# A change to a kernel

A Trainium2 kernel in raw Bass. Each change is traced through the code before it is run; then its result is given, and at the end why.

## The inputs

From the reference program:

~~~python
D_MODEL = 1024
BATCH = 1
SEQ = 256
DEPTH = 1
N_MIXERS = 4
RMS_EPS = 1e-6
N_MOD = 6
SB_HEADS = 16
SB_HEAD_DIM = D_MODEL // SB_HEADS
SB_QBLOCK = 128
GLA_HEADS = 4
GLA_DK = D_MODEL // (2 * GLA_HEADS)
GLA_DV = D_MODEL // GLA_HEADS
GLA_GATE_RANK = 16
GLA_GATE_TAU = 16.0
GLA_CHUNK = 64
GLA_IN = 2 * GLA_HEADS * GLA_DK + 2 * GLA_HEADS * GLA_DV + GLA_GATE_RANK
CONV_WIDTH = 3
DIL_PATTERNS = ((128, 1), (512, 4), (2048, 16))
DIL_GROUPS = len(DIL_PATTERNS)
DIL_HEADS = 8
DIL_HEAD_DIM = 64
DIL_QBLOCK = 128
MOE_GROUPS = 4
MOE_PER_GROUP = 8
MOE_EXPERTS = MOE_GROUPS * MOE_PER_GROUP
MOE_TOPK = 2
MOE_D_FF = D_MODEL // 2
MOE_BLOCK = 128
N_SB = (DEPTH + 3) // N_MIXERS
N_GLA = (DEPTH + 2) // N_MIXERS
N_CONV = (DEPTH + 1) // N_MIXERS
N_DIL = DEPTH // N_MIXERS
CHUNK = 64
M_HEADS = 4
M_HEAD_DIM = D_MODEL // M_HEADS
M_WIDTH = M_HEADS * M_HEAD_DIM
CONV_K = 4
SGU_BLOCK = 128
SGU_GROUPS = 4
SGU_WIDTH = D_MODEL
SGU_GROUP_DIM = SGU_WIDTH // SGU_GROUPS
def setup_inputs(seed=0):
    out = dict(first_inputs(seed))
    for name, value in second_inputs(seed + 1).items():
        if name != "x":
            out[name + "_2"] = value
    return out
def setup_inputs(seed=0):
    import zlib
    import numpy as np
    out = dict(_drawn_inputs(seed))
    spreads = {}
    factors = {'ada_b': 3.695,
     'norm_g': 4.145,
     'moe_b_grp': 8.0,
     'moe_b_exp': 8.0,
     'mlstm_conv_b_2': 8.0,
     'mlstm_b_igate_2': 200.0,
     'mlstm_head_norm_g_2': 4.508,
     'sgu_norm_g_2': 4.004,
     'sgu_norm_b_2': 30.099,
     'ffn2_norm_g_2': 3.111}
    for name, (base, spread) in spreads.items():
        noise = np.random.default_rng([zlib.crc32(name.encode()), seed]).standard_normal(out[name].shape)
        drawn = base * np.exp(spread * noise) if base else spread * noise
        out[name] = __import__('jax').numpy.asarray(drawn.astype(out[name].dtype))
    for name, factor in factors.items():
        out[name] = (out[name] * factor).astype(out[name].dtype)
    return out
~~~

## The kernel

This version passes the check below. Parts that the changes do not touch are left out, as marked.

~~~python
from contextlib import ExitStack
import concourse.bass as bass
from concourse import mybir
FP32 = mybir.dt.float32
INT32 = mybir.dt.int32
F32R = mybir.dt.float32r
ALU = mybir.AluOpType
ACT = mybir.ActivationFunctionType
AX = mybir.AxisListType.X
P = 128
D = 1024
T = 256
NT = T // P
KD = D // P
NB = 512
RMS_EPS = 1e-6
LN_EPS = 1e-5
HEADS, DH = 16, 64
BLK = 3 * P
GROUPS, EXPERTS, FF_E = 4, 32, 512
CAP = 32
EG = P // CAP
NEG = EXPERTS // EG
# ... lines 24 to 27 left out
MH, MD = 4, 256
# ... lines 29 to 36 left out
class BankPlan:
    def __init__(self):
        self.uses, self.emptied, self.filled, self.turn = {}, [0] * 8, [0] * 8, 0
    def use(self, name, bank=None, fills=1):
        if bank is None:
            bank = self.turn % 8
            self.turn += 1
        self.uses[name] = (bank, self.emptied[bank], self.filled[bank])
        self.emptied[bank] += 1
        self.filled[bank] += fills
def plan_banks():
    plan = BankPlan()
    def transposes(j):
        for tt in range(NT):
            for half in range(2):
                plan.use(("T", j, tt, half))
    for j in range(5):
        if j < 4:
            plan.use(("ada", j))
        if j:
            plan.use(("mod", j - 1))
    transposes(0)
    for u in range(4):
        for i in range(2):
            plan.use(("qk", u, i))
    for u in range(2):
        for tt in range(NT):
            plan.use(("v", u, tt))
    for h in range(HEADS + 2 * SKEW):
        if h < HEADS:
# ... lines 67 to 75 stand in the diff
        for tt in range(NT):
# ... lines 77 to 82 stand in the diff
        for j in range(FF // 256):
            plan.use(("gate", n, j), bank=2 * (j % 2))
            plan.use(("up", n, j), bank=2 * (j % 2) + 1)
        for i in range(4):
            plan.use(("down", n, i), bank=4 + i)
    transposes(2)
    plan.use(("cols",))
    ffn(0)
    plan.turn = 0
    transposes(3)
    plan.use(("if",))
    for u in range(4):
        for i in range(2):
            plan.use(("cq", u, i))
        if u == 0:
            plan.use(("B",))
        if u == 2:
            plan.use(("uT",))
        if u == 3:
            plan.use(("Mbc", 0))
            plan.use(("Mbc", 1))
            plan.use(("Mt",))
            plan.use(("ws",))
    for u in range(2):
        for tt in range(NT):
            plan.use(("mv", u, tt))
    for u in range(4):
        for tt in range(NT):
            plan.use(("mz", u, tt))
        plan.use(("s", u))
    for u in range(2):
        for h in (2 * u, 2 * u + 1):
            for tt in range(NT):
                plan.use(("num", h, tt))
        for tt in range(NT):
            plan.use(("mo", u, tt))
    for u in range(2):
        for tt in range(NT):
            plan.use(("mgm", u, tt))
    for tt in range(NT):
        for half in range(2):
            plan.use(("sv", tt, half))
    for u in range(2):
        for tt in range(NT):
            plan.use(("mgs", u, tt))
    transposes(4)
    for u in range(2):
        for tt in range(NT):
            plan.use(("mout", u, tt))
    transposes(5)
    ffn(1)
    return plan.uses
# ... lines 135 to 145 left out
def build_program(nc, x_in, c_in, ada_w, ada_b, norm_g, final_g, sb_w_in, sb_w_out, moe_w_grp, moe_b_grp,
                  moe_w_exp, moe_b_exp, moe_w_gate, moe_w_up, moe_w_down, ffn1_norm_g, ffn1_w_in, ffn1_w_out,
                  mix_norm_g, w_mix_in, conv_w, conv_b, b_igate, b_fgate, head_g, sgu_g, sgu_b, sgu_w_s,
                  sgu_b_s, w_mix_out, ffn2_norm_g, ffn2_w_in, ffn2_w_out, final2_g, out):
    uses = plan_banks()
    ctx = ExitStack()
    with ctx:
        def place(name, offset, shape, dt=FP32):
# ... lines 154 to 156 left out
            assert offset + size <= REST_END, name
            return nc.alloc_sbuf_tensor_at(name, [shape[0], size], dt, offset=BASE + 4 * offset), size
        def sb(name, shape, dt=FP32):
            t, size = place(name, at[0], shape, dt)
            at[0] += -(-size // 8) * 8
            assert at[0] <= REST, (name, at)
            return shaped(t[:], shape[1:])
# ... lines 164 to 169 left out
        def area(name, offset, *sizes, dt=FP32):
            return shaped(place(name, offset, [P, *sizes], dt)[0][:], sizes)
# ... lines 172 to 174 left out
        TAIL, TAIL_END, REST, REST_END = RING_B * SLOT, RING_A * SLOT, 32792, 53192
        at = [TAIL_END]
        x = sb("x", [P, NT, D])
        hn_at = at[0]
        hn = sb("hn", [P, NT, D])
        gain0 = sb("gain0", [P, D])
        gain1 = sb("gain1", [P, D])
        ident = sb("ident", [P, P])
        neg_ge = sb("neg_ge", [P, P])
        neg_ones = sb("neg_ones", [P, P])
        ones = sb("ones", [P, P])
        lt = sb("lt", [P, P])
        le = sb("le", [P, P])
        pick = sb("pick", [MH, MH, P])
        iota = sb("iota", [P, EXPERTS])
        iotam = sb("iotam", [P, EXPERTS])
        ccol = sb("ccol", [P, 2, KD])
        ss = sb("ss", [P, 7, NT])
        eps = sb("eps", [P, 2])
        rs = sb("rs", [P, 7, NT])
        wr = sb("wr", [P, KD, GROUPS + EXPERTS])
# ... lines 196 to 205 stand in the diff
        ring = area("ring", 0, TAIL_END)
        hT = area("hT", REST, KD, T)
        oT = hT
        modb = area("modb", REST + 2048, 6, D)
        qkT = area("qkT", REST + 8192, 2 * KD, T)
        vtok = area("vtok", REST + 12288, NT, D)
        att_az = area("att_az", REST + 14336, 4, BLK)
        att_sp = area("att_sp", REST + 15872, 4, BLK)
        att_a = area("att_a", REST + 17408, 4, BLK)
        crep = area("crep", REST + 18944, KD, CAP)
        early_at = [REST + 14336, REST + 2048 + 2 * D]
        ewh = [area(f"ewh{i}", early_at[i], HALF, dt=F32R) for i in range(2)]
        ewl = [area(f"el{i}", early_at[i] + HALF, HALF, dt=F32R) for i in range(2)]
# ... lines 219 to 224 stand in the diff
        m_wT = area("m_wT", REST + 9728, NT, P)
        m_sg = area("m_sg", REST + 9984, FF_E)
        m_h = area("m_h", REST + 10496, FF_E)
        m_hT = area("m_hT", REST + 11008, KF_E, P)
        m_y = area("m_y", REST + 11520, D)
# ... lines 230 to 236 left out
        assert TAIL + 6 * HALF <= TAIL_END
        actTh = area("actTh", REST, NF, T, dt=F32R)
        actTl = area("actTl", REST + 5632, NF, T, dt=F32R)
        sil = area("sil", REST + 11264, 2, NB)
        prod = area("prod", REST + 12288, 2, NB)
        mqkT = area("mqkT", REST, 2 * KD, T)
        sig_o = area("sig_o", REST, NT, D)
        sig_gm = area("sig_gm", REST + 2048, NT, D)
        conv = area("conv", REST + 4096, 2, NB)
        sdec = area("sdec", REST + 4096, 2, BLK)
        vx = area("vx", REST + 5120, NT, MH, MD + 1)
        zu = area("zu", REST + 7176, NT, D)
        wrows = area("wrows", REST + 7176, SG, P)
        zv = area("zv", REST + 9224, NT, D)
        decay = area("decay", REST + 11272, MH, BLK)
        wsT = area("wsT", REST + 12808, SG, P)
        gain_sg = area("gain_sg", REST + 13320, D)
        gain_sb = area("gain_sb", REST + 14344, D)
        wifh = area("wifh", REST + 15368, KD, 2 * MH, dt=F32R)
        wifl = area("wifl", REST + 15432, KD, 2 * MH, dt=F32R)
        small = area("small", REST + 15496, 800)
        mT = small[0:MH, 536:536 + T]
        assert REST + 15496 + 800 <= HOLE
# ... lines 260 to 275 left out
        x_in_s, c_in_s, ada_b_s, rt_s, colrow_s, ws_s, if_s, gsg_s, out_s = (sem(n) for n in (
            "x_landed", "c_landed", "ada_b_landed", "router_landed", "colrows_landed", "ws_landed", "if_landed",
            "gain_sg_landed", "out_stored"))
        gain_in = [sem(f"gain_landed{i}") for i in range(8)]
        part_s = sem("ada_part")
        hTh_s = sem("hT_high")
        ada_b2_s = sem("ada_b_rest_landed")
# ... lines 283 to 292 left out
        dve_s, act_s, pool_s = sem("dve_steps"), sem("act_steps"), sem("pool_steps")
# ... lines 294 to 313 left out
        def await_unit_used(eng, unit):
            kind, u = unit
            if kind == "qkv":
                eng.wait_ge(early_l, 2 * (u + 1))
            else:
                await_full(eng, {"ada": ("ada", u), "out": ("out", u, 1)}[kind])
# ... lines 320 to 328 left out
        def filled(ins, name):
            ins.then_inc(bank_full[uses[name][0]], 1)
        def await_full(eng, name, nth=1):
            b, _, f = uses[name]
            eng.wait_ge(bank_full[b], f + nth)
            return psum[:, b, :]
        def emptied(ins, name):
            ins.then_inc(bank_free[uses[name][0]], 1)
        def await_copied(eng, name):
# ... lines 338 to 344 stand in the diff
                    "gm": 6 * D + 2 * MH, "gs": 7 * D + 2 * MH}
        mix_units = [("q", 0), ("q", 1), ("k", 0), ("k", 1), ("v", 0), ("v", 1), ("z", 2), ("z", 3),
                     ("z", 0), ("z", 1), ("o", 0), ("o", 1), ("gm", 0), ("gm", 1), ("gs", 0), ("gs", 1)]
        n_in, n_out = FF // 256, -(-NF // 4)
        units_b = [("in", 0, j) for j in range(n_in)] + [("down", 0, j) for j in range(n_out)]
# ... lines 350 to 411 left out
        mixin_v = w_mix_in[0].rearrange("(k p) n -> p k n", p=P)
# ... lines 413 to 422 left out
        def _(sp):
            def load_k(slot, view, cols, landed):
                dst = by_k(slot)
                for a in range(2):
                    sp.dma_start(dst[:, 4 * a:4 * a + 4, :], view[:, 4 * a:4 * a + 4, cols:cols + NB])\
                      .then_inc(landed, 16)
            for n, (kind, j) in enumerate(units_a):
                if n >= RING_A:
                    await_unit_used(sp, units_a[n - RING_A])
                view = {"ada": ada_v, "qkv": sbin_v, "out": sbout_v}[kind]
                load_k(slot_a(n), view, j * NB, wa_in[n % RING_A])
            def expert_units(first, g, it, S, landed):
                for u in range(UNITS_PER_GROUP):
                    n = first + u
                    if S is main and isinstance(it, int) and u < RING_A:
                        await_unit_used(sp, units_a[NA - RING_A + u])
# ... lines 439 to 466 left out
            for n, unit in enumerate(units_b):
# ... lines 468 to 486 left out
                elif unit[0] == "mix":
                    load_k(dst, mixin_v, mix_cols[unit[1]] + NB * unit[2], s)
                else:
                    load_k(dst, mixout_v, NB * unit[1], s)
        @block.gpsimd
        def _(pool):
            chain = Chain(pool, pool_s)
            g = nc.gpsimd
            for t, v in ((ident, 0.0), (neg_ge, -1.0), (lt, 1.0), (le, 1.0), (pick, 0.0), (strip, 0.0)):
                last = chain.step(g.memset(t, v))
            g.memset(neg_ones, -1.0).then_inc(consts, 1)
            g.memset(ones, 1.0).then_inc(consts, 1)
# ... lines 499 to 509 left out
            g.affine_select(out=pick, in_=pick, compare_op=ALU.not_equal, fill=1.0, base=0,
                            pattern=[[-1, MH], [0, P]], channel_multiplier=1).then_inc(consts, 1)
            for e in range(EG):
                chain.link(g.affine_select(out=strip, in_=strip, compare_op=ALU.not_equal, fill=1.0, base=-CAP * e,
                                           pattern=[[0, P]], channel_multiplier=1))
            g.iota(iota, pattern=[[1, EXPERTS]], base=0, channel_multiplier=0,
                   allow_small_or_imprecise_dtypes=True).then_inc(consts, 1)
            g.iota(iotam, pattern=[[1, EXPERTS]], base=-64, channel_multiplier=0,
# ... lines 518 to 523 left out
            for h in range(HEADS + SKEW):
                if h < HEADS:
# ... lines 526 to 534 left out
            for h in range(MH):
# ... lines 536 to 539 left out
            pool.wait_ge(gain_in[5], 16)
            for tt in range(NT):
                for u in range(2):
                    await_copied(pool, ("mo", u, tt))
                g.tensor_tensor(out=sig_o[:, tt, :], in0=sig_o[:, tt, :], in1=gain1, op=ALU.mult).then_inc(gg_s, 1)
            for u in range(2):
                sl = slice(NB * u, NB * u + NB)
                for tt in range(NT):
                    pool.wait_ge(gg_s, tt + 1)
                    await_copied(pool, ("mgm", u, tt))
# ... lines 550 to 552 left out
        def _(act):
            a = nc.scalar
            chain = Chain(act, act_s)
            def row(v):
                return v.partition_broadcast(P)
            act.dma_start(ccol[:, 0, :], c_in[0].rearrange("(p k) -> p k", k=KD)).then_inc(c_in_s, 16)
            act.dma_start(x, x_in[0].rearrange("(t p) d -> p t d", p=P)).then_inc(x_in_s, 16)
            modb_row = modb.rearrange("p a d -> p (a d)")[0:1, :]
            act.dma_start(modb_row[:, 0:2 * D], ada_b[0:1, 0:2 * D]).then_inc(ada_b_s, 16)
            act.dma_start(gain0, row(norm_g[0, 0])).then_inc(gain_in[0], 16)
            act.wait_ge(c_in_s, 16)
            a.activation(ccol[:, 1, :], ccol[:, 0, :], ACT.Silu).then_inc(c_silu, 1)
            def squares(i, tiles=range(NT)):
# ... lines 566 to 569 left out
                for tt in tiles:
                    if 1 <= i <= 3:
                        act.wait_ge(x_ready, NT * (i - 1) + tt + 1)
                    elif i:
                        await_copied(act, {4: ("down", 0, 2 * tt + 1), 5: ("mout", 1, tt), 6: ("down", 1, 2 * tt + 1)}[i])
                    a.activation(hn[:, tt, :], x[:, tt, :], ACT.Square, scale=D ** -0.5, accum_out=ss[:, i, tt:tt + 1])\
# ... lines 576 to 581 left out
                act.wait_ge(var_ready, n + 1)
                a.activation(var, var, ACT.Sqrt, bias=eps[:, 1:2]).then_inc(inv_ready, 1)
            def transposed(j):
                for half in range(2):
                    b = await_full(act, ("T", j, 0, half))
                    emptied(a.activation(hT[:, 4 * half:4 * half + 4, 0:P], by_k(b, 4), ACT.Copy),
# ... lines 588 to 605 stand in the diff
                if h >= 2:
                    await_early_used(act, h - 2)
                a.activation(early_half(h, ewh), early_raw(h), ACT.Copy).then_inc(early_h, 1)
            early_high(0)
            early_high(1)
            for tt in range(NT):
                for half in range(2):
                    b = await_full(act, ("T", 0, tt, half))
                    a.activation(ehTh[:, 4 * half:4 * half + 4, P * tt:P * tt + P], by_k(b, 4), ACT.Copy)\
# ... lines 615 to 620 stand in the diff
                emptied(a.activation(qkT[:, 4 * u:4 * u + 2, :], by_k(b, 2), ACT.Copy,
                                     scale=DH ** -0.5 if u < 2 else 1.0), ("qk", u, 0))
                early_high(2 * u + 3)
            early_high(10)
            early_high(11)
            await_early_used(act, 11)
            act.dma_start(modb_row[:, 2 * D:], ada_b[0:1, 2 * D:]).then_inc(ada_b2_s, 16)
            a.preload_act_table_set("natural_log_exp_and_others")
            for h in range(HEADS + SKEW + 1):
                if h < HEADS:
# ... lines 631 to 637 left out
                if h >= SKEW + 1:
                    g = h - SKEW - 1
                    await_copied(act, ("z", g))
# ... lines 641 to 646 left out
            act.dma_start(gain1, row(ffn1_norm_g[0])).then_inc(gain_in[3], 16)
# ... lines 648 to 651 left out
            a.activation(route[:, 64:128], route[:, 64:128], ACT.Exp).then_inc(r_exp, 1)
            def expert_copies(it, S):
                act.wait_ge(S.x_full, it + 1)
                a.activation(m_xT[:, 0:4, :], by_k(psum[:, 0, :], 4), ACT.Copy).then_inc(S.xa, 1)
                await_units(act, S, it, KD)
# ... lines 657 to 662 stand in the diff
            act.wait_ge(r_done, 1)
            longest = act.value_load(maxcount, min_val=0, max_val=T)
            with act.If(longest > CAP):
                with act.Fori(0, ROUNDS - 1) as r:
                    with act.If(longest > (r + 1) * CAP):
# ... lines 668 to 672 left out
            def split_to(limit):
                while given[0] < min(limit, len(halves)):
# ... lines 675 to 683 left out
                    if units_b[n] == ("down", units_b[n][1], n_out - 1):
                        assert NF - 4 * (n_out - 1) == 2
                    a.activation(dst, src, ACT.Copy).then_inc(split_h, 1)
# ... lines 687 to 692 left out
            def high_of_hT():
                for tt in range(NT):
                    for half in range(2):
                        b = await_full(act, ("T", turn[0], tt, half))
                        a.activation(hTh[:, 4 * half:4 * half + 4, P * tt:P * tt + P], by_k(b, 4), ACT.Copy)\
# ... lines 698 to 700 left out
            def ffn(n):
                def silu(j):
# ... lines 703 to 705 left out
                    emptied(a.activation(sil[:, j % 2, :], b, ACT.Silu), ("gate", n, j))
                def high(j):
                    act.wait_ge(prod_s, n * n_in + j + 1)
                    a.activation(actTh[:, 2 * j:2 * j + 2, :], by_k(prod[:, j % 2, :], 2), ACT.Copy)\
# ... lines 710 to 721 left out
            act.dma_start(gain0, row(mix_norm_g[0])).then_inc(gain_in[4], 16)
            high_of_hT()
            b = await_full(act, ("cols",))
            emptied(a.activation(cols, b[:, 0:84], ACT.Copy), ("cols",))
            act.wait_ge(if_s, 48)
            a.activation(wifh, wif, ACT.Copy).then_inc(wif_s, 1)
            act.dma_start(gain1, row(head_g[0])).then_inc(gain_in[5], 16)
# ... lines 729 to 732 left out
            act.dma_start(gain_sg, row(sgu_g[0])).then_inc(gsg_s, 16)
            act.dma_start(gain_sb, row(sgu_b[0])).then_inc(gsg_s, 16)
            act.dma_start(gain0, row(ffn2_norm_g[0])).then_inc(gain_in[6], 16)
# ... lines 736 to 752 left out
            def qk_silu(n):
                await_copied(act, ("cq", n // 2, n % 2))
# ... lines 755 to 763 left out
            def decays():
                for i in range(2):
                    await_copied(act, ("Mbc", i))
                    for h in (2 * i, 2 * i + 1):
                        a.activation(decay[:, h, :], decay[:, h, :], ACT.Exp, scale=-1.0).then_inc(d_s, 1)
                await_copied(act, ("Mt",))
                a.activation(small[:, 160:168], small[:, 160:168], ACT.Exp, scale=-1.0).then_inc(em_s, 1)
            def copies(name, u, dst, func, tiles=(0, 1)):
                for tt in tiles:
                    b = await_full(act, (name, u, tt))
                    emptied(a.activation(dst(tt), b, func), (name, u, tt))
            def part(t, u):
                return lambda tt: t[:, tt, NB * u:NB * u + NB]
            def spatial_weights():
                b = await_full(act, ("ws",))
                emptied(a.activation(wsT, by_k(b, 4), ACT.Copy), ("ws",))
            def v_copy(u):
                b = await_full(act, ("mv", u, 0))
                emptied(a.activation(vx[:, 0, 2 * u:2 * u + 2, 0:MD], by_k(b, 2), ACT.Copy), ("mv", u, 0))
            def heads(u):
                for h in (2 * u, 2 * u + 1):
                    for tt in range(NT):
                        b = await_full(act, ("num", h, tt))
                        a.activation(hm[:, tt, MD * h:MD * h + MD], b[:, 0:MD], ACT.Copy)
                        emptied(a.activation(small[:, 432 + 2 * h + tt:433 + 2 * h + tt], b[:, MD:MD + 1], ACT.Copy),
# ... lines 789 to 808 left out
            act.dma_start(gain1, row(final2_g)).then_inc(gain_in[7], 16)
# ... lines 810 to 820 left out
        def _(dve):
# ... lines 822 to 824 left out
            def norm(i, gain, shift=None, dst=hn, ready=None, tiles=range(NT)):
                for tt in tiles:
                    dve.wait_ge(rs_ready, NT * i + tt + 1)
                    link(v.reciprocal(rs[:, i, tt:tt + 1], rs[:, i, tt:tt + 1]))
                    ins = v.scalar_tensor_tensor(dst[:, tt, :], x[:, tt, :], rs[:, i, tt:tt + 1], gain,
                                                 ALU.mult, ALU.mult)
                    if shift is not None:
                        link(ins)
                        ins = v.tensor_tensor(dst[:, tt, :], dst[:, tt, :], shift, ALU.add)
                    ins.then_inc(hn_ready if ready is None else ready, 1)
            def transposed(j):
                for half in range(2):
                    b = await_full(dve, ("T", j, 1, half))
                    emptied(v.tensor_copy(hT[:, 4 * half:4 * half + 4, P:T], by_k(b, 4)), ("T", j, 1, half))
            dve.wait_ge(c_silu, 1)
            v.tensor_copy(crep, ccol[:, 1, :].unsqueeze(2).to_broadcast([P, KD, CAP])).then_inc(c_rep, 1)
            def ada_part(j):
                b = await_full(dve, ("ada", j))
                if j >= 2:
                    await_full(dve, ("mod", j - 2))
                emptied(v.tensor_copy(adp[:, j % 2, :], b), ("ada", j))
                await_copied(dve, ("ada", j))
                r = adp[0:1, j % 2, :]
                v.tensor_tensor(r, r, modb[0:1, j // 2, NB * (j % 2):NB * (j % 2) + NB], ALU.add).then_inc(part_s, 1)
            def ada_sum(j):
                b = await_full(dve, ("mod", j))
                emptied(v.tensor_copy(modb[:, j // 2, NB * (j % 2):NB * (j % 2) + NB], b), ("mod", j))
            dve.wait_ge(ada_b_s, 16)
            for j in range(5):
                if j < 4:
                    ada_part(j)
                if j:
                    ada_sum(j - 1)
            await_copied(dve, ("mod", 3))
            dve.wait_ge(gain_in[0], 16)
            link(v.scalar_tensor_tensor(modb[:, 1, :], modb[:, 1, :], 1.0, gain0, ALU.add, ALU.mult))
            norm(0, modb[:, 1, :], modb[:, 0, :])
            await_full(dve, ("T", 0, 1, 1))
            for tt in range(NT):
                for half in range(2):
# ... lines 865 to 867 left out
                    emptied(v.tensor_tensor(ehTl[sl], by_k(b, 4), ehTh[sl].bitcast(FP32), ALU.subtract),
# ... lines 869 to 875 left out
            for u in range(4):
                early_rest(2 * u + 2)
                b = await_full(dve, ("qk", u, 1))
                emptied(v.tensor_scalar(qkT[:, 4 * u + 2:4 * u + 4, :], by_k(b, 2),
                                        DH ** -0.5 if u < 2 else 1.0, None, ALU.mult), ("qk", u, 1))
                early_rest(2 * u + 3)
            for u in range(2):
                if u == 0:
                    early_rest(10)
                for tt in range(NT):
                    b = await_full(dve, ("v", u, tt))
                    emptied(v.tensor_copy(vtok[:, tt, NB * u:NB * u + NB], b), ("v", u, tt))
                if u == 0:
                    early_rest(11)
            dve.wait_ge(ada_b2_s, 16)
# ... lines 891 to 897 left out
            for h in range(HEADS + 2 * SKEW + 2):
                if 1 <= h <= HEADS:
                    softplus_head(h - 1)
                if SKEW + 1 <= h <= HEADS + SKEW:
                    g = h - SKEW - 1
                    b = await_full(dve, ("z", g), 2)
# ... lines 904 to 919 stand in the diff
                for tt in range(NT):
                    b = await_full(dve, ("out", u, tt))
                    step = adp[:, tt, :]
                    ins = v.tensor_tensor(step, b, modb[:, 2, NB * u:NB * u + NB], ALU.mult)
                    emptied(ins, ("out", u, tt))
                    await_copied(dve, ("out", u, tt))
                    part = x[:, tt, NB * u:NB * u + NB]
                    ins = v.tensor_tensor(part, part, step, ALU.add)
                    if u == 1:
                        ins.then_inc(x_ready, 1)
                        norm(1, modb[:, 4, :], modb[:, 3, :], tiles=[tt])
# ... lines 931 to 937 left out
            gl_e = rt(0, NT, GROUPS)
            ex = rt(64, NT, EXPERTS)
            logit = rt(128, NT, 36)
            gl, el = logit[:, :, 0:GROUPS], logit[:, :, GROUPS:]
            ohg, t4, negm = rt(208, NT, GROUPS), rt(216, NT, GROUPS), rt(224, NT, GROUPS)
            one_of = rt(240, NT, EXPERTS)
            pm, t32 = rt(304, NT, EXPERTS), rt(368, NT, EXPERTS)
            oh1, oh2, chosen = rt(432, NT, EXPERTS), rt(496, NT, EXPERTS), rt(560, NT, EXPERTS)
# ... lines 946 to 949 left out
            def wide8(s):
                return s.unsqueeze(3).to_broadcast([P, NT, GROUPS, EXPERTS // GROUPS])
            def by_group(s):
                return s.rearrange("p a (g e) -> p a g e", g=GROUPS)
            dve.wait_ge(rt_s, 64)
            b = await_full(dve, ("router", 0))
            ins = v.tensor_tensor(logit, b[:, 0:P].rearrange("p (a n) -> p a n", a=NT)[:, :, 0:36],
                                  rbias.unsqueeze(1).to_broadcast([P, NT, 36]), ALU.add)
            emptied(ins, ("router", 0))
            await_copied(dve, ("router", 0))
# ... lines 960 to 966 left out
            first_max(ohg, gl, gmax, GROUPS, t4)
            v.tensor_tensor(gl_e, gl, wide(gmax, GROUPS), ALU.subtract).then_inc(r_diff, 1)
# ... lines 969 to 972 left out
            v.tensor_tensor(ex, t32, wide(emax, EXPERTS), ALU.subtract).then_inc(r_diff, 1)
# ... lines 974 to 978 left out
            link(v.tensor_tensor(one_of, ex, wide(esum, EXPERTS), ALU.mult))
            link(v.tensor_tensor(by_group(pm), by_group(one_of), wide8(t4), ALU.add))
            first_max(oh1, pm, p1, EXPERTS, t32)
            link(v.scalar_tensor_tensor(pm, oh1, -4.0, pm, ALU.mult, ALU.add))
            first_max(oh2, pm, p2, EXPERTS, t32)
# ... lines 984 to 989 left out
            link(v.tensor_tensor(gw, oh1, wide(p1, EXPERTS), ALU.mult))
            link(v.tensor_tensor(t32, oh2, wide(p2, EXPERTS), ALU.mult))
            link(v.tensor_tensor(gw, gw, t32, ALU.add))
            b = await_full(dve, ("router", 1))
# ... lines 994 to 996 left out
            ins = v.scalar_tensor_tensor(posm, b[:, 0:64].rearrange("p (a n) -> p a n", a=NT), 1.0, chosen,
                                         ALU.add, ALU.mult)
            emptied(ins, ("router", 1))
            await_copied(dve, ("router", 1))
            link(v.tensor_scalar(posm, posm, -1.0, None, ALU.add))
            def expert_steps(g, it, S, steps):
# ... lines 1003 to 1007 left out
                v.tensor_tensor(m_sel, slots, per_slot(posm), ALU.is_equal).then_inc(S.steps, 1)
                dve.wait_ge(S.steps, steps)
                v.tensor_tensor(m_wsel, m_sel, per_slot(gw), ALU.mult).then_inc(S.sel, 1)
# ... lines 1011 to 1016 left out
                for half in range(2):
                    sl = slice(NB * half, NB * half + NB)
                    v.tensor_tensor(m_y[:, sl], psum[:, 6 + half, :], modb[:, 5, sl], ALU.mult).then_inc(S.y, 1)
                dve.wait_ge(S.c_full, it + 1)
                for tt in range(NT):
                    for half in range(2):
                        part = x[:, tt, NB * half:NB * half + NB]
# ... lines 1024 to 1029 stand in the diff
            longest = dve.value_load(maxcount, min_val=0, max_val=T)
            with dve.If(longest > CAP):
                dve.sem_inc(over.acc, 1)
                with dve.Fori(0, ROUNDS - 1) as r:
                    with dve.If(longest > (r + 1) * CAP):
                        v.tensor_scalar(posm, posm, float(-CAP), None, ALU.add).then_inc(over.steps, 1)
# ... lines 1036 to 1039 left out
            dve.sem_inc(x_ready, NT)
            dve.wait_ge(gain_in[2], 16)
# ... lines 1042 to 1055 left out
            def rest_of_hT():
                for tt in range(NT):
                    for half in range(2):
# ... lines 1059 to 1062 left out
                        emptied(v.tensor_tensor(hTl[sl], by_k(b, 4), hTh[sl].bitcast(FP32), ALU.subtract), name)
                turn[0] += 1
            def ffn(n):
                def product(j):
                    await_copied(dve, ("gate", n, j))
# ... lines 1068 to 1070 left out
                    emptied(v.tensor_tensor(prod[:, j % 2, :], sil[:, j % 2, :], b, ALU.mult), ("up", n, j))
                    await_copied(dve, ("up", n, j))
                    dve.sem_inc(prod_s, 1)
# ... lines 1074 to 1084 left out
            def down(n, tt):
                for half in range(2):
                    name = ("down", n, 2 * tt + half)
                    b = await_full(dve, name)
                    part = x[:, tt, NB * half:NB * half + NB]
                    emptied(v.scalar_tensor_tensor(part, b, 0.5, part, ALU.mult, ALU.add), name)
            norm(2, gain0, dst=x, ready=x_ready)
            dve.wait_ge(gain_in[3], 16)
            norm(3, gain1)
# ... lines 1094 to 1096 left out
            v.tensor_tensor(wifl, wif, wifh.bitcast(FP32), ALU.subtract).then_inc(wif_s, 1)
            ffn(0)
            dve.wait_ge(gain_in[4], 16)
# ... lines 1100 to 1110 left out
            uT = small[0:MH, 168:168 + T]
            mix0 = at_b["mix", "q", 0]
            def gates_in():
                dve.wait_ge(if_s, 48)
                b = await_full(dve, ("if",))
                ins = v.tensor_tensor(gates, b[:, 0:16].rearrange("p (a n) -> p a n", a=NT),
                                      gbias.unsqueeze(1).to_broadcast([P, NT, 2 * MH]), ALU.add)
                emptied(ins, ("if",))
                await_copied(dve, ("if",))
                v.scalar_tensor_tensor(fabs3, gates[:, :, MH:], -1.0, gates[:, :, MH:], ALU.mult, ALU.max)\
                 .then_inc(zf_s, 1)
                dve.wait_ge(fl_s, 1)
                v.scalar_tensor_tensor(lf, gates[:, :, MH:], 0.0, fabs3, ALU.min, ALU.subtract).then_inc(lf_s, 1)
            def conv_pair(u):
                for k in range(1, CONV_K):
                    for i in range(2):
# ... lines 1127 to 1131 left out
                        for f in range(2):
# ... lines 1133 to 1135 left out
                            ins = v.scalar_tensor_tensor(o, b[:, T * f:T * f + T - k], w, o, ALU.mult, ALU.add)
                        if k == CONV_K - 1:
                            emptied(ins, ("cq", u, i))
# ... lines 1139 to 1144 left out
            def running():
                b = await_full(dve, ("B",))
                emptied(v.tensor_copy(b8, b[:, 0:8].rearrange("p (a n) -> p a n", a=NT)), ("B",))
                await_copied(dve, ("B",))
                v.tensor_tensor(u8, gates[:, :, 0:MH], b8, ALU.subtract).then_inc(u_s, 1)
            def maxima():
                b = await_full(dve, ("uT",))
                emptied(v.tensor_copy(uT, b[0:MH, 0:T]), ("uT",))
                await_copied(dve, ("uT",))
# ... lines 1154 to 1181 left out
            def spatial_stats():
                for tt in range(NT):
                    for u in range(2):
                        await_copied(dve, ("mz", u, tt))
# ... lines 1186 to 1205 left out
            def head_stats():
                for n in range(8):
                    await_copied(dve, ("num", n // 2, n % 2))
# ... lines 1209 to 1230 left out
            def spatial_out():
                for tt in range(NT):
                    for half in range(2):
                        b = await_full(dve, ("sv", tt, half))
                        for i in range(2):
                            s = 2 * half + i
                            part = zu[:, tt, SGC * s:SGC * s + SGC]
                            ins = v.scalar_tensor_tensor(part, b[:, SGC * i:SGC * i + SGC], cols[:, 80 + s:81 + s],
                                                         part, ALU.add, ALU.mult)
                        emptied(ins, ("sv", tt, half))
            def merge(u):
                sl = slice(NB * u, NB * u + NB)
                for tt in range(NT):
                    await_copied(dve, ("sv", tt, u))
                    await_copied(dve, ("mgs", u, tt))
                    link(v.tensor_tensor(zu[:, tt, sl], zu[:, tt, sl], zv[:, tt, sl], ALU.mult))
                    ins = v.tensor_tensor(hn[:, tt, sl], hn[:, tt, sl], zu[:, tt, sl], ALU.add)
# ... lines 1248 to 1260 left out
            def spatial_mask():
                await_copied(dve, ("ws",))
# ... lines 1263 to 1275 left out
            def mixed(u, tt):
                b = await_full(dve, ("mout", u, tt))
                part = x[:, tt, NB * u:NB * u + NB]
                emptied(v.tensor_tensor(part, part, b, ALU.add), ("mout", u, tt))
            step(mix0 + 16, lambda: mixed(0, 0), lambda: mixed(0, 1))
            split_to(first_half[mix0 + 18] + 1)
            dve.wait_ge(gain_in[6], 16)
# ... lines 1283 to 1287 left out
            dve.wait_ge(gain_in[7], 16)
            for tt in range(NT):
                down(1, tt)
                norm(6, gain1, tiles=[tt])
        @block.tensor
        def _(pe):
            t = nc.tensor
            def transposes(j, tiles=range(NT)):
                for tt in tiles:
                    pe.wait_ge(hn_ready, NT * j + tt + 1)
                    for half in range(2):
# ... lines 1299 to 1302 left out
                        filled(last, ("T", j, tt, half))
            def await_hT(j):
                for tt in range(NT):
                    for half in range(2):
                        await_copied(pe, ("T", j, tt, half))
# ... lines 1308 to 1333 left out
            def token_unit(names, w, src, between=None):
                for tt, name in enumerate(names):
# ... lines 1336 to 1341 left out
                    filled(last, name)
            def split_feature_unit(names, take, src):
                for name in names:
# ... lines 1345 to 1351 left out
                    filled(last, name)
            def split_token_unit(names, take, src):
                banks = [open_bank(pe, name) for name in names]
                for i in range(2):
                    h, uh, ul, done = take()
                    uh, ul = by_k(uh, 4), by_k(ul, 4)
                    for tt in range(NT):
# ... lines 1359 to 1362 left out
                        if i == 1:
                            filled(last, names[tt])
                    done(h, last)
            def ada(j):
                w = landed_a(("ada", j))
                b = open_bank(pe, ("ada", j))
                for k in range(KD):
                    e = k % EG
                    last = t.matmul(b[CAP * e:CAP * e + CAP, :], crep[:, k, :], w[:, k, :],
                                    start=(k < EG), stop=(k >= EG))
                filled(last, ("ada", j))
# ... lines 1374 to 1380 stand in the diff
                if j < 4:
                    ada(j)
                if j:
                    ada_sum(j - 1)
            transposes(0)
# ... lines 1386 to 1390 left out
            for u in range(4):
                for i in range(2):
                    await_copied(pe, ("qk", u, i))
            for u in range(2):
                for tt in range(NT):
                    await_copied(pe, ("v", u, tt))
            for h in range(HEADS + 2 * SKEW):
                if h < HEADS:
# ... lines 1399 to 1404 left out
                    filled(last, ("z", h))
                if SKEW <= h < HEADS + SKEW:
# ... lines 1407 to 1413 left out
                    filled(last, ("z", g))
                if h >= 2 * SKEW:
                    g = h - 2 * SKEW
                    po = DH * (g % 2)
                    b = open_bank(pe, ("o", g // 2)) if g % 2 == 0 else bank(("o", g // 2))
                    pe.wait_ge(z_am, g + 1)
                    w = att_a[:, g % 4, :]
                    t.matmul(b[po:po + DH, 0:T], vtok[:, 0, DH * g:DH * g + DH], w[:, 0:T], start=True, stop=False)
# ... lines 1422 to 1430 stand in the diff
            for u in range(2):
                token_unit([("out", u, 0), ("out", u, 1)], landed_a(("out", u)), oT,
                           (lambda: transposes(1, [0])) if u == 1 else None)
            pe.wait_ge(rt_s, 64)
            b = open_bank(pe, ("router", 0))
            for tt in range(NT):
                if tt:
                    transposes(1, [tt])
                for half in range(2):
                    await_copied(pe, ("T", 1, tt, half))
                for k in range(KD):
# ... lines 1442 to 1447 stand in the diff
            t.matmul(b[:, 0:32], lt, chosen[:, 0, :], start=True, stop=True)
            t.matmul(b[:, 32:64], ones, chosen[:, 0, :], start=True, stop=False)
            t.matmul(b[:, 32:64], lt, chosen[:, 1, :], start=False, stop=True)
            t.matmul(b[:, 64:96], ones, chosen[:, 0, :], start=True, stop=False)
            last = t.matmul(b[:, 64:96], ones, chosen[:, 1, :], start=False, stop=True)
            filled(last, ("router", 1))
            for name in [("T", 1, tt, i) for tt in range(NT) for i in range(2)] + [("router", 0), ("router", 1)]:
                await_copied(pe, name)
            def expert_group(it, S, first, landed):
# ... lines 1457 to 1482 left out
                for f in range(KF_E):
# ... lines 1484 to 1486 left out
                    for half in range(2):
                        for e in range(EG):
                            last = t.matmul(psum[CAP * e:CAP * e + CAP, 6 + half, :], m_hT[:, f, CAP * e:CAP * e + CAP],
                                            w[:, e, NB * half:NB * half + NB], start=(f == 0), stop=(f == KF_E - 1))
                    last.then_inc(S.used, 1)
                for half in range(2):
                    pe.wait_ge(S.y, 2 * it + (half + 1))
                    for tt in range(NT):
                        last = t.matmul(psum[:, 2 * tt + half, :], m_wT[:, tt, :], m_y[:, NB * half:NB * half + NB],
# ... lines 1496 to 1501 left out
            with pe.If(longest > CAP):
                pe.sem_inc(over.used, RING_A)
# ... lines 1504 to 1511 left out
            pe.wait_ge(colrow_s, 48)
            b = open_bank(pe, ("cols",))
            filled(t.transpose(b[:, 0:84], rows84, ident[0:84, 0:84]), ("cols",))
            def ffn(n):
                for j in range(n_in):
                    banks = [open_bank(pe, (kind, n, j)) for kind in ("gate", "up")]
                    for f in range(2):
                        h, uh, ul, _ = next_half()
                        for i, kind in enumerate(("gate", "up")):
# ... lines 1521 to 1523 left out
                            if f == 1:
                                filled(last, (kind, n, j))
                        half_done(h, last)
                banks = [open_bank(pe, ("down", n, i)) for i in range(4)]
                def down(c, tt, weights):
                    uh, ul = by_k(weights[0], 2), by_k(weights[1], 2)
                    for half in range(2):
                        tok, col = slice(P * tt, P * tt + P), slice(NB * half, NB * half + NB)
                        last = product(banks[2 * tt + half], (actTh[:, c, tok], actTl[:, c, tok]),
                                       (uh[:, c % 2, col], ul[:, c % 2, col]), c == 0, c == NF - 1)
                        if c == NF - 1:
                            filled(last, ("down", n, 2 * tt + half))
# ... lines 1536 to 1554 left out
            filled(last, ("if",))
            lf = small[:, 120:128].rearrange("p (a n) -> p a n", a=NT)
            u8 = small[:, 128:136].rearrange("p (a n) -> p a n", a=NT)
            for u in range(4):
                split_feature_unit([("cq", u, 0), ("cq", u, 1)], next_half, (hTh, hTl))
                if u == 0:
# ... lines 1561 to 1563 left out
                    t.matmul(b[:, 4:8], ones, lf[:, 0, :], start=True, stop=False)
                    filled(t.matmul(b[:, 4:8], le, lf[:, 1, :], start=False, stop=True), ("B",))
                if u == 2:
                    b = open_bank(pe, ("uT",))
                    pe.wait_ge(u_s, 1)
                    t.transpose(b[0:MH, 0:P], u8[:, 0, :], ident)
# ... lines 1570 to 1599 left out
            for u in range(2):
                for tt in range(NT):
                    await_copied(pe, ("mv", u, tt))
            for u in range(2):
                for h in (2 * u, 2 * u + 1):
                    await_copied(pe, ("s", h))
# ... lines 1606 to 1652 left out
~~~

## The check

Each version is built for the chip and then run in the instruction-level simulator with its race detector on. The run must end, and the outputs must be finite and agree with the reference within bounds. A version can fail by a data race, a semaphore race, a deadlock, NaN or inf, wrong values, a read of memory that it has not written, or a refusal by the build. The simulator fills memory that was never written with NaN and refuses most reads of bytes that still belong to an earlier tile.

## Change 1, to the kernel above

~~~diff
--- before.py
+++ after.py
@@ -67,9 +67,9 @@
             plan.use(("z", h), bank=h % 4, fills=2)
         if h >= 2 * SKEW and h % 2 == 0:
             plan.use(("o", h // 2 - SKEW), bank=4 + (h // 2) % 2, fills=0)
-        if h < HEADS and h % 2 == 1:
+        if h < 12 and h % 2 == 1:
             plan.use(("ada", 4 + h // 2), bank=6)
-        if 3 <= h <= HEADS + 1 and h % 2 == 1:
+        if 3 <= h <= 13 and h % 2 == 1:
             plan.use(("mod", 4 + h // 2 - 1), bank=7)
     plan.turn = 0
     for u in range(2):
@@ -77,6 +77,9 @@
             plan.use(("out", u, tt))
     transposes(1)
     plan.use(("router", 0))
+    for kind in ("ada", "mod"):
+        for j in (10, 11):
+            plan.use((kind, j))
     plan.use(("router", 1))
     def ffn(n):
         plan.turn = 0
@@ -196,10 +199,8 @@
         rbias = sb("rbias", [P, GROUPS + EXPERTS])
         gbias = sb("gbias", [P, 2 * MH])
         wif = sb("wif", [P, KD, 2 * MH])
-        assert P == 2 * NT * EXPERTS
-        strip = sb("strip", [P, P])
-        posm, gw = (strip[:, i * NT * EXPERTS:(i + 1) * NT * EXPERTS].rearrange("p (a e) -> p a e", a=NT)
-                    for i in range(2))
+        posm = sb("posm", [P, NT, EXPERTS])
+        gw = sb("gw", [P, NT, EXPERTS])
         maxcount = sb("maxcount", [1, 1], INT32)
         rows84 = sb("rows84", [84, P])
         psum = ctx.enter_context(nc.psum_tensor("psum", [P, 8, NB], FP32))
@@ -219,6 +220,7 @@
         ehTh = area("ehTh", REST, KD, T, dt=F32R)
         ehTl = area("ehTl", hn_at, KD, T, dt=F32R)
         adp = area("adp", REST + 19200, 2, NB)
+        strip = area("strip", REST + 20224, P)
         m_sel = area("m_sel", REST + 8192, NT, EG, CAP)
         m_wsel = area("m_wsel", REST + 8448, NT, EG, CAP)
         m_xT = area("m_xT", REST + 8704, KD, P)
@@ -338,7 +340,8 @@
             b, n, _ = uses[name]
             eng.wait_ge(bank_free[b], n + 1)
         units_a = [("ada", j) for j in range(4)] + [("qkv", j) for j in range(6)]
-        units_a += [("ada", j) for j in range(4, 12)] + [("out", j) for j in range(2)]
+        units_a += [("ada", j) for j in range(4, 10)] + [("out", j) for j in range(2)]
+        units_a += [("ada", j) for j in (10, 11)]
         at_a = {u: n for n, u in enumerate(units_a)}
         NA = len(units_a)
         mix_cols = {"q": 0, "k": D, "v": 2 * D, "o": 3 * D, "z": 4 * D + 2 * MH,
@@ -588,18 +591,6 @@
                             ("T", j, 0, half))
             act.wait_ge(consts, 11)
             squares(0)
-            act.dma_start(gain1, row(norm_g[0, 1])).then_inc(gain_in[1], 16)
-            with nc.allow_non_contiguous_dma(reason="36 router columns"):
-                act.dma_start(wr[:, :, 0:GROUPS], moe_w_grp[0].rearrange("(k p) n -> p k n", p=P)).then_inc(rt_s, 16)
-                act.dma_start(wr[:, :, GROUPS:], moe_w_exp[0].rearrange("(k p) n -> p k n", p=P)).then_inc(rt_s, 16)
-                act.dma_start(wif, mixin_v[:, :, 4 * D:4 * D + 2 * MH]).then_inc(if_s, 16)
-            act.dma_start(rbias[:, 0:GROUPS], row(moe_b_grp[0])).then_inc(rt_s, 16)
-            act.dma_start(rbias[:, GROUPS:], row(moe_b_exp[0])).then_inc(rt_s, 16)
-            act.dma_start(gbias[:, 0:MH], row(b_igate[0])).then_inc(if_s, 16)
-            act.dma_start(gbias[:, MH:], row(b_fgate[0])).then_inc(if_s, 16)
-            act.dma_start(rows84[0:64, :], conv_w[0].rearrange("j (f p) -> (j f) p", p=P)).then_inc(colrow_s, 16)
-            act.dma_start(rows84[64:80, :], conv_b[0].rearrange("(f p) -> f p", p=P)).then_inc(colrow_s, 16)
-            act.dma_start(rows84[80:84, :], sgu_b_s[0]).then_inc(colrow_s, 16)
             def early_high(h):
                 n = at_a["qkv", h // 2]
                 act.wait_ge(wa_in[n % RING_A], 32 * (n // RING_A + 1))
@@ -615,6 +606,18 @@
                      .then_inc(early_hT, 1)
             act.wait_ge(hn_ready, NT)
             act.dma_start(gain0, row(final_g)).then_inc(gain_in[2], 16)
+            act.dma_start(gain1, row(norm_g[0, 1])).then_inc(gain_in[1], 16)
+            with nc.allow_non_contiguous_dma(reason="36 router columns"):
+                act.dma_start(wr[:, :, 0:GROUPS], moe_w_grp[0].rearrange("(k p) n -> p k n", p=P)).then_inc(rt_s, 16)
+                act.dma_start(wr[:, :, GROUPS:], moe_w_exp[0].rearrange("(k p) n -> p k n", p=P)).then_inc(rt_s, 16)
+                act.dma_start(wif, mixin_v[:, :, 4 * D:4 * D + 2 * MH]).then_inc(if_s, 16)
+            act.dma_start(rbias[:, 0:GROUPS], row(moe_b_grp[0])).then_inc(rt_s, 16)
+            act.dma_start(rbias[:, GROUPS:], row(moe_b_exp[0])).then_inc(rt_s, 16)
+            act.dma_start(gbias[:, 0:MH], row(b_igate[0])).then_inc(if_s, 16)
+            act.dma_start(gbias[:, MH:], row(b_fgate[0])).then_inc(if_s, 16)
+            act.dma_start(rows84[0:64, :], conv_w[0].rearrange("j (f p) -> (j f) p", p=P)).then_inc(colrow_s, 16)
+            act.dma_start(rows84[64:80, :], conv_b[0].rearrange("(f p) -> f p", p=P)).then_inc(colrow_s, 16)
+            act.dma_start(rows84[80:84, :], sgu_b_s[0]).then_inc(colrow_s, 16)
             for u in range(4):
                 early_high(2 * u + 2)
                 b = await_full(act, ("qk", u, 0))
@@ -657,6 +660,14 @@
                 a.activation(m_sg, psum[:, 4, :], ACT.Silu).then_inc(S.sg, 1)
                 act.wait_ge(S.hT_full, it + 1)
                 a.activation(m_hT, by_k(psum[:, 2, :], 4), ACT.Copy).then_inc(S.hT, 1)
+            for j in (10, 11):
+                b = await_full(act, ("ada", j))
+                emptied(a.activation(adp[:, j % 2, :], b, ACT.Copy), ("ada", j))
+                await_copied(act, ("ada", j))
+                act.sem_inc(part_s, 1)
+            for j in (10, 11):
+                b = await_full(act, ("mod", j))
+                emptied(a.activation(modb[:, 5, NB * (j % 2):NB * (j % 2) + NB], b, ACT.Copy), ("mod", j))
             a.preload_act_table_set("silu_and_others")
             with act.Fori(0, NEG) as g:
                 expert_copies(g, main)
@@ -904,16 +915,16 @@
                     if g >= 4:
                         dve.wait_ge(z_o, g - 3)
                     emptied(v.tensor_scalar(att_a[:, g % 4, :], b[:, 0:BLK], 0.0, None, ALU.min), ("z", g))
-                if 2 <= h <= HEADS and h % 2 == 0:
+                if 2 <= h <= 12 and h % 2 == 0:
                     ada_part(4 + h // 2 - 1)
-                if 4 <= h <= HEADS + 2 and h % 2 == 0:
+                if 4 <= h <= 14 and h % 2 == 0:
                     ada_sum(4 + h // 2 - 2)
                 if h >= 2 * SKEW + 2 and h % 2 == 0:
                     p = h // 2 - SKEW - 1
                     b = bank(("o", p))
                     dve.wait_ge(z_o, 2 * p + 2)
                     emptied(v.tensor_copy(oT[:, p, :], b[:, 0:T]), ("o", p))
-            await_copied(dve, ("mod", 11))
+            await_copied(dve, ("mod", 9))
             dve.wait_ge(gain_in[1], 16)
             link(v.scalar_tensor_tensor(modb[:, 4, :], modb[:, 4, :], 1.0, gain1, ALU.add, ALU.mult))
             for u in range(2):
@@ -1024,6 +1035,7 @@
                         last = v.tensor_tensor(part, part, psum[:, 2 * tt + half, :], ALU.add)
                 last.then_inc(S.acc, 1)
                 dve.wait_ge(S.acc, it + 2)
+            await_copied(dve, ("mod", 11))
             dve.sem_inc(main.acc, 1)
             with dve.Fori(0, NEG) as g:
                 expert_steps(g, g, main, g + 1)
@@ -1374,7 +1386,11 @@
             def ada_sum(j):
                 b = open_bank(pe, ("mod", j))
                 pe.wait_ge(part_s, j + 1)
-                filled(t.matmul(b, strip, adp[:, j % 2, :], start=True, stop=True), ("mod", j))
+                last = t.matmul(b, strip, adp[:, j % 2, :], start=True, stop=(j < 10))
+                if j >= 10:
+                    last = t.matmul(b, ones[0:1, :], modb[0:1, j // 2, NB * (j % 2):NB * (j % 2) + NB],
+                                    start=False, stop=True)
+                filled(last, ("mod", j))
             pe.wait_ge(consts, 11)
             pe.wait_ge(c_rep, 1)
             for j in range(5):
@@ -1422,9 +1438,9 @@
                     last = t.matmul(b[po:po + DH, P:T], vtok[:, 1, DH * g:DH * g + DH], w[:, T:BLK],
                                     start=False, stop=True)
                     last.then_inc(z_o, 1)
-                if h < HEADS and h % 2 == 1:
+                if h < 12 and h % 2 == 1:
                     ada(4 + h // 2)
-                if 3 <= h <= HEADS + 1 and h % 2 == 1:
+                if 3 <= h <= 13 and h % 2 == 1:
                     ada_sum(4 + h // 2 - 1)
             for p in range(KD):
                 await_copied(pe, ("o", p))
@@ -1442,6 +1458,11 @@
                     last = t.matmul(b[:, 64 * tt:64 * tt + 36], hT[:, k, P * tt:P * tt + P], wr[:, k, :],
                                     start=(k == 0), stop=(k == KD - 1))
             filled(last, ("router", 0))
+            for j in (10, 11):
+                ada(j)
+            pe.wait_ge(ada_b2_s, 16)
+            for j in (10, 11):
+                ada_sum(j)
             chosen = route[:, 560:560 + NT * EXPERTS].rearrange("p (a n) -> p a n", a=NT)
             b = open_bank(pe, ("router", 1))
             pe.wait_ge(r_sel, 1)
~~~

### Trace

1. Hunks in order.
   - Plan, attention loop: ("ada", j) and ("mod", j) stop at j=9 (banks 6, 7).
   - Plan, router: ada 10, 11 and mod 10, 11 go between the two router uses.
   - `posm` and `gw` become own `sb` buffers; `strip` becomes an `area` at REST + 20224.
   - `units_a`: ada 10, 11 move behind out 0, 1.
   - ACT: eleven constant loads (gain1, wr, wif, rbias, gbias, rows84) move after the `hn_ready` wait.
   - ACT: gains copies into `adp` and `modb[:, 5]`, with two increments of `part_s`.
   - DVE: loop bounds shrink; the wait on mod 11 becomes mod 9; a wait on mod 11 precedes `main.acc`.
   - PE: `ada_sum` gets a bias matmul for j >= 10; the attention bounds shrink; the late ada and mod work follows router 0.

2. Loop bounds. The plan and PE use odd h < 12: h=1 gives ada 4, h=5 gives ada 6, h=11 gives ada 9. For mod, h=3 gives 4 and h=13 gives 9. On DVE, `ada_part` runs at even h from 2 to 12 (4 to 9), and `ada_sum` at 4 to 14 (4 to 9). All three cover the same set. `modb[:, 4]` is filled by j=8 and 9, so the new `await_copied(dve, ("mod", 9))` covers the scale step.

3. Banks. After `plan.turn = 0` out takes 0 to 3, transposes(1) takes 4 to 7, and router 0 takes bank 0. Then ada 10 is bank 1, ada 11 bank 2, mod 10 bank 3, mod 11 bank 4, router 1 bank 5. The former occupants of banks 1 to 3 are out tiles emptied by DVE; those of 4 and 5 are T(1,0,*) emptied by ACT. `open_bank` is not printed, but the evacuations also precede: before router 0 finishes, PE awaits every T(1, tt, half), and those follow the out evacuations through x and norm(1). The later T(2) move to banks 6, 7, 0, 1 and cols to 2. T(2) waits on `hn_ready` 5 and 6, signalled by norm(3) after DVE's expert accumulation. The PE lines placing transposes(2) before cols are left out; the plan lists them in that order.

4. Weight ring. Ada 0-3 are n=0-3, qkv 4-9, ada 4-9 are 10-15, out 16-17, ada 10-11 are 18-19; NA stays 20. The fixed buffers before REST sum to about 8.2K words, so REST = 32792 fits RING_A=6 with 4096-word slots. Then n=18 waits for ada 6 and n=19 for ada 7, both in the attention loop. The first six expert units wait for n=14 to 19: ada 8, ada 9, out 0, out 1, ada 10, ada 11. `await_unit_used` looks each up by name, so the last two slots are held until the late matmuls finish.

5. Space and aliases. `posm` and `gw` take 64 words each, exactly the old 128 of `strip`. `strip` ends at 32792 + 20224 + 128 = 53144, under REST_END 53192. Just below lie `crep` (18944 to 19200) and `adp` (19200 to 20224), disjoint. `att_a` ends at 18944 and the early weights at 18432 if HALF is 2048. `strip` is written by `g.memset` and the affine selects; PE waits `consts` 11 before its first use. Is anything laid over `crep`, `adp` or `strip` during the router, now that they live longer? The printed expert areas end at 12544. The addresses of `route` and of lines 230 to 236 are left out, so this stays a small open risk.

6. `adp` reuse. ACT writes `adp[:, 0, :]` at j=10 and `adp[:, 1, :]` at j=11. Earlier readers are PE in mod 8 and 9, and DVE in `part += step`. PE issued mod 9 before ada 10, and the Trainium skill's TensorE page states that matmuls start and complete in program order, so ada 10 being full covers them. DVE's last adds carry `x_ready`, on which ACT's squares(1) wait before this point. Both hazards close.

7. `part_s`. DVE raises it for j=0 to 9, giving 10. ACT then performs `await_copied(act, ("ada", j))` and `act.sem_inc(part_s, 1)`, giving 11 and 12. Can ACT's increment satisfy an earlier wait? PE passes `ada_sum(9)`, which needs 10, before issuing ada 10, and ACT waits for ada 10 full. No increment is ambiguous. `adp` has landed before the increment since the copy's own completion is awaited.

8. Bias. For j < 10 DVE adds the bias to row 0 of `adp`. For j >= 10 the pair is `strip` with start=True, stop=False, then `ones[0:1, :]` by `modb[0:1, 5, ...]` with start=False, stop=True. The second has K=1, 128 output partitions and 512 fp32 columns: one bank, both operands in SBUF at partition 0. It adds the bias once to every row, the same sum as before. The row comes from the DMA on `ada_b2_s`, and `pe.wait_ge(ada_b2_s, 16)` precedes it. No j below 10 writes `modb` index 5. ACT overwrites partition 0 only after `await_full(act, ("mod", j))`, so PE's read is finished.

9. Does ACT, now ahead of `expert_copies`, create a cycle? ACT waits for ada 10, which PE issues right after router 0 with no need of ACT's later work. PE then waits `part_s` 11, raised by ACT after its router Exp; that Exp needs only DVE's `r_diff`, from router 0. Both ada tiles are filled before either sum, so ACT's first loop finishes. PE's mod tiles follow, then router 1, which needs DVE's `r_sel`. DVE reaches its mod 11 wait afterwards, and ACT needs nothing from it until the experts. No cycle. Copy is in every activation set per the Trainium skill's ScalarE page, so the Exp set still loaded is harmless.

10. Expert entry. PE's list before the experts omits the four new names. Could it overwrite banks 3 or 4 while ACT reads them? The expert matmuls consume `m_sel` and values derived from it. DVE writes it inside `expert_steps`, after `await_copied(dve, ("mod", 11))`. The exact PE wait lines are left out, but data dependence on `S.sel` places them later. Is mod 10's copy also covered? It precedes mod 11's on ACT, whose queue the Trainium skill's PSUM page calls strict FIFO. Queue order alone is weaker than completion order; however, the passing `heads` likewise signals only its second activation for two consecutive writes, with `head_stats` waiting on that one signal. The ada banks are safe through `part_s`.

11. Moved loads. Waits on `gain_in[1]`, `rt_s` 64, `if_s` 48 and `colrow_s` 48 come after attention or later; the counts 4, 3 and 3 times 16 are unchanged. Destinations are fixed `sb` buffers, and no use of them is printed before the new load point. `gain1` is next overwritten by its ffn load, still behind the attention loop in ACT's program.

12. Weighing: no certain fault appears. The riskiest new access is DVE's read of `modb[:, 5]`, now written by ACT; `await_copied(dve, ("mod", 11))` before `main.acc` closes it. The remaining doubt is an unseen alias over `crep`, `adp` or `strip`. The forecast is a pass.

Verdict before the run: it passes the check (chance of passing: 83 in 100).

### Result

The version passed the check.

## Why change 1 passed

A near version failed with a data race:

~~~text
RaceCondition: Single-core race (core 0)
WRITE(strip_70) without proper synchronization with prior op READ(strip_70) which is PE instruction #781, but this WRITE is only synchronized with PE instructions through #762.
Prior Instruction I-3878 :  PE Matmult wait:S[ada_part]>=12 out=[dt.float32@psum_set+2048:[[4096, 128], [1, 512]]] in=[dt.float32@adp_88_set+512:[[1024, 128], [1, 512]], dt.float32@strip_70_set:[[128, 128], [1, 128]]] start_tensor_calc=True stop_tensor_calc=False tile_size=(128, 128) tile_position=(0, 0) 
[cut]
~~~

From that version to this one:

~~~diff
--- before.py
+++ after.py
@@ -200,8 +200,6 @@
         gbias = sb("gbias", [P, 2 * MH])
         wif = sb("wif", [P, KD, 2 * MH])
-        assert P == 2 * NT * EXPERTS
-        strip = sb("strip", [P, P])
-        posm, gw = (strip[:, i * NT * EXPERTS:(i + 1) * NT * EXPERTS].rearrange("p (a e) -> p a e", a=NT)
-                    for i in range(2))
+        posm = sb("posm", [P, NT, EXPERTS])
+        gw = sb("gw", [P, NT, EXPERTS])
         maxcount = sb("maxcount", [1, 1], INT32)
         rows84 = sb("rows84", [84, P])
@@ -223,4 +221,5 @@
         ehTl = area("ehTl", hn_at, KD, T, dt=F32R)
         adp = area("adp", REST + 19200, 2, NB)
+        strip = area("strip", REST + 20224, P)
         m_sel = area("m_sel", REST + 8192, NT, EG, CAP)
         m_wsel = area("m_wsel", REST + 8448, NT, EG, CAP)
~~~

The change moves the last two strip sums, ("mod", 10) and ("mod", 11), behind router 0, where DVE is already computing the routing. DVE's guard before routing is now `await_copied(dve, ("mod", 9))`, so it covers neither late sum. What keeps the case right is `posm = sb(...)`, `gw = sb(...)` and the separate `strip = area("strip", REST + 20224, P)`: DVE's routing results no longer lie over an operand that PE still reads.

The near version kept `posm` and `gw` as halves of `strip`. Its message names PE instruction #781, waiting for `ada_part` 12, reading `adp` at element 512 and writing PSUM at element 2048, which is bank 4: the first matmul of ("mod", 11). From #762 to it lie 8 + 8 ada matmuls, 2 for ("mod", 10) and 1, that is 19, so #762 is likely router 0's last matmul. The unnamed write is then likely `link(v.tensor_tensor(gw, oh1, wide(p1, EXPERTS), ALU.mult))`, which stands before DVE's wait for router 1. Before the change, `await_copied(dve, ("mod", 11))` ahead of the out steps protected the sharing.

The rule, from the message: one engine's write must be synchronized with another engine's prior read of the same bytes.

The trace in hindsight. The forecast was right. Step 5 came closest: it recounted 64 + 64 words and placed `strip` clear of `adp`, ending at 53144 under 53192. It asked only what is laid over `strip` now, not why the sharing had to end: DVE writes `gw` while PE still reads `strip` for ("mod", 11). Step 12 therefore named the `modb[:, 5]` read as riskiest and missed the danger the near version met. Steps 4, 6, 7 and 8 recount correctly. Step 3 rested on the left-out `open_bank`, step 5 on left-out addresses, step 10 on left-out PE waits and on `heads` by analogy; the pass settles those doubts for the simulator, not for a chip.

To carry over. When work is moved later past another engine's phase, list every buffer it reads, find what shares those bytes, and check whether the wait that ended the sharing still covers the moved reads.
